# A change to a kernel

A Trainium2 kernel in Tile. Each change is traced through the code before it is run; then its result is given, and at the end why.

## The inputs

From the reference program:

~~~python
D_MODEL = 2048
BATCH = 1
SEQ = 256
DEPTH = 1
DEC_BATCH = 8
DEC_SEQ = 4
PAST_LEN = 2048
PAGE_SIZE = 128
POOL_WINDOWS = (2, 4, 8, 16)
N_POOL_GROUPS = len(POOL_WINDOWS)
POOL_GROUP = D_MODEL // 16
POOL_WIDTH = N_POOL_GROUPS * POOL_GROUP
POOL_BUF = max(POOL_WINDOWS) - 1
CONV_WIDTH = D_MODEL // 2
CONV_K = 3
CONV_BUF = CONV_K - 1
CHUNK = 128
N_SGU_GROUPS = 4
SGU_GROUP = D_MODEL // 16
SGU_WIDTH = N_SGU_GROUPS * SGU_GROUP
N_BRANCH = 3
D_FF = 4 * D_MODEL
N_MOD = 6
EPS = 1e-6
OFF_POOL = 0
OFF_CONV = OFF_POOL + POOL_WIDTH
OFF_SGU = OFF_CONV + 3 * CONV_WIDTH
OFF_GATE = OFF_SGU + 2 * SGU_WIDTH
N_IN = OFF_GATE + N_BRANCH * D_MODEL
kernel_name = "hybrid_pool_conv_sgu_decoder_step"
_drawn_inputs = setup_inputs
def setup_inputs(seed: int = 0) -> dict:
    key = jax.random.key(seed)
    ks = jax.random.split(key, 24)
    f32 = jnp.float32
    nrm = lambda k, shape, s: jax.random.normal(k, shape, f32) * s
    return {
        "x_prompt": nrm(ks[0], (BATCH, SEQ, D_MODEL), 1.0),
        "x_sample": nrm(ks[1], (DEC_BATCH, DEC_SEQ, D_MODEL), 1.0),
        "state_pool": nrm(ks[2], (DEPTH, DEC_BATCH, POOL_BUF, POOL_WIDTH), 1.0),
        "state_conv": nrm(ks[3], (DEPTH, DEC_BATCH, CONV_BUF, CONV_WIDTH), 1.0),
        "c_prompt": nrm(ks[4], (BATCH, D_MODEL), 1.0),
        "c_sample": nrm(ks[5], (DEC_BATCH, D_MODEL), 1.0),
        "norm1": 1.0 + nrm(ks[6], (DEPTH, D_MODEL), 0.05),
        "norm2": 1.0 + nrm(ks[7], (DEPTH, D_MODEL), 0.05),
        "w_ada": nrm(ks[8], (DEPTH, D_MODEL, N_MOD * D_MODEL), 0.5 * D_MODEL ** -0.5),
        "b_ada": nrm(ks[9], (DEPTH, N_MOD * D_MODEL), 0.02),
        "w_in": nrm(ks[10], (DEPTH, D_MODEL, N_IN), D_MODEL ** -0.5),
        "w_pool_grp": nrm(ks[11], (DEPTH, N_POOL_GROUPS, POOL_GROUP, POOL_GROUP), POOL_GROUP ** -0.5),
        "pool_scale": 1.0 + nrm(ks[12], (DEPTH, POOL_WIDTH), 0.1),
        "w_conv": nrm(ks[13], (DEPTH, CONV_K, CONV_WIDTH), CONV_K ** -0.5),
        "sgu_norm": 1.0 + nrm(ks[14], (DEPTH, SGU_WIDTH), 0.05),
        "w_sgu": nrm(ks[15], (DEPTH, N_SGU_GROUPS, CHUNK, CHUNK), CHUNK ** -0.5),
        "b_sgu": 1.0 + nrm(ks[16], (DEPTH, N_SGU_GROUPS, CHUNK), 0.1),
        "w_br_pool": nrm(ks[17], (DEPTH, POOL_WIDTH, D_MODEL), POOL_WIDTH ** -0.5),
        "w_br_conv": nrm(ks[18], (DEPTH, CONV_WIDTH, D_MODEL), CONV_WIDTH ** -0.5),
        "w_br_sgu": nrm(ks[19], (DEPTH, SGU_WIDTH, D_MODEL), SGU_WIDTH ** -0.5),
        "w_out": nrm(ks[20], (DEPTH, D_MODEL, D_MODEL), D_MODEL ** -0.5),
        "w_ff1": nrm(ks[21], (DEPTH, D_MODEL, D_FF), D_MODEL ** -0.5),
        "w_ff2": nrm(ks[22], (DEPTH, D_FF, D_MODEL), D_FF ** -0.5),
        "final_norm": 1.0 + nrm(ks[23], (D_MODEL,), 0.05),
    }
def setup_inputs(seed=0):
    import zlib
    import numpy as np
    out = dict(_drawn_inputs(seed))
    spreads = {}
    factors = {'pool_scale': 3.845, 'b_sgu': 4.886, 'norm2': 3.189}
    for name, (base, spread) in spreads.items():
        noise = np.random.default_rng([zlib.crc32(name.encode()), seed]).standard_normal(out[name].shape)
        drawn = base * np.exp(spread * noise) if base else spread * noise
        out[name] = __import__('jax').numpy.asarray(drawn.astype(out[name].dtype))
    for name, factor in factors.items():
        out[name] = (out[name] * factor).astype(out[name].dtype)
    return out
~~~

## The kernel

This version passes the check below.

~~~python
from contextlib import ExitStack
import concourse.bass as bass
import concourse.tile as tile
from concourse import mybir
from concourse.masks import make_identity
from concourse._compat import with_exitstack
F32 = mybir.dt.float32
F32R = mybir.dt.float32r
AF = mybir.ActivationFunctionType
ALU = mybir.AluOpType
AX = mybir.AxisListType
P = 128
D = 2048
KT = D // P
TP = 256
NS = 8
TS = 4
T = TP + NS * TS
NSEQ = NS + 1
TU = T + NSEQ + 1
EPS = 1e-6
OFF_P, OFF_XC, OFF_BC, OFF_CC, OFF_U, OFF_V, OFF_G = 0, 512, 1536, 2560, 3584, 4096, 4608
SQRT_2_PI = 0.7978845608028654
RAW = 9
LOOK_SPLIT = 3
@with_exitstack
def decoder_step(ctx: ExitStack, tc: tile.TileContext, A: dict, O: dict):
    nc = tc.nc
    V, S, G, PE = nc.vector, nc.scalar, nc.gpsimd, nc.tensor
    const = ctx.enter_context(tc.tile_pool(name="const", bufs=1))
    rawp = ctx.enter_context(tc.tile_pool(name="rawp", bufs=RAW))
    whp = ctx.enter_context(tc.tile_pool(name="whp", bufs=4))
    wlp = ctx.enter_context(tc.tile_pool(name="wlp", bufs=4))
    actp = ctx.enter_context(tc.tile_pool(name="actp", bufs=16))
    gp = ctx.enter_context(tc.tile_pool(name="gp", bufs=11))
    sp = ctx.enter_context(tc.tile_pool(name="sp", bufs=2))
    psA = ctx.enter_context(tc.tile_pool(name="psA", bufs=6, space=bass.MemoryType.PSUM))
    psB = ctx.enter_context(tc.tile_pool(name="psB", bufs=2, space=bass.MemoryType.PSUM))
    def raw(shape=(P, 2, 512)):
        return rawp.tile(list(shape), F32, tag="raw", name="raw")
    def gtile(shape=(P, 4, T)):
        return gp.tile(list(shape), F32, tag="g", name="g")
    def atile(dt=F32R, shape=(P, 4, TU)):
        return actp.tile(list(shape), dt, tag="act", name="act")
    def bankA():
        return psA.tile([P, 512], F32, tag="acc", name="acc")
    def bankB():
        return psB.tile([P, 512], F32, tag="misc", name="misc")
    cc = gtile((P, 2, 256))
    c72 = cc[0:72, 0, :]
    nc.sync.dma_start(out=c72[0:8, :], in_=A["c_prompt"].rearrange("o (i f) -> (o i) f", f=256))
    nc.sync.dma_start(out=c72[8:72, :], in_=A["c_sample"].rearrange("n (i f) -> (n i) f", f=256))
    xs = []
    for tt, (src, rows) in enumerate(((A["x_prompt"][0, 0:128, :], 128), (A["x_prompt"][0, 128:256, :], 128),
                                      (A["x_sample"].rearrange("n t d -> (n t) d"), 32))):
        halves = []
        for hf in range(2):
            t_ = atile(F32, (P, 1024))
            nc.sync.dma_start(out=t_[:rows], in_=src[:, hf * 1024:(hf + 1) * 1024])
            halves.append(t_)
        xs.append((halves, rows))
    vecs = gtile((P, 2, P))
    vecA = vecs[:, 0, :]
    G.dma_start(out=vecA[0:96], in_=A["b_ada"].rearrange("o (r f) -> (o r) f", f=P))
    G.dma_start(out=vecA[96:112], in_=A["norm1"].rearrange("o (r f) -> (o r) f", f=P))
    G.dma_start(out=vecA[112:128], in_=A["norm2"].rearrange("o (r f) -> (o r) f", f=P))
    NB = 44
    vecB = vecs[0:NB, 1, :]
    G.dma_start(out=vecB[0:4], in_=A["pool_scale"].rearrange("o (r f) -> (o r) f", f=P))
    G.dma_start(out=vecB[4:28], in_=A["w_conv"].rearrange("o k (r f) -> (o k r) f", f=P))
    G.dma_start(out=vecB[28:44], in_=A["final_norm"].rearrange("(r f) -> r f", f=P))
    ident = const.tile([P, P], F32, name="ident")
    make_identity(nc, ident)
    ones = const.tile([P, P], F32, name="ones")
    V.memset(ones, 1.0)
    th = cc[0:72, 1, :]
    S.activation(out=th, in_=c72, func=AF.Tanh, scale=0.5)
    V.scalar_tensor_tensor(out=th, in0=th, scalar=1.0, in1=c72, op0=ALU.add, op1=ALU.mult)
    V.tensor_scalar_mul(th, th, 0.5)
    cT = const.tile([P, KT, 32], F32, name="cT")
    V.memset(cT, 0.0)
    cps = bankB()
    for hf in range(2):
        PE.transpose(out=cps[:, hf * 72:hf * 72 + 72], in_=th[:, hf * P:(hf + 1) * P], identity=ident[:72, :72])
    V.tensor_copy(out=cT.rearrange("p (i h) s -> p h i s", h=2)[:, :, :, 0:NSEQ],
                  in_=cps[:, 0:144].rearrange("p (h s i) -> p h i s", h=2, i=8))
    vT = const.tile([P, P + NB], F32, name="vT")
    def prep_vec():
        vps = bankB()
        PE.transpose(out=vps[:, 0:P], in_=vecA, identity=ident)
        PE.transpose(out=vps[:, P:P + NB], in_=vecB, identity=ident[:NB, :NB])
        V.tensor_copy(out=vT, in_=vps[:, 0:P + NB])
    bT, n1T, n2T = vT[:, 0:96], vT[:, 96:112], vT[:, 112:128]
    psT, wcT, fnT = vT[:, 128:132], vT[:, 132:156], vT[:, 156:172]
    H = [None] * 4
    st = {}
    mod = const.tile([P, 6, KT, NSEQ], F32, name="mod")
    def mod_rows(m, k0, n):
        dst = mod[:, m, k0:k0 + n, :]
        V.tensor_tensor(out=dst, in0=dst, in1=bT[:, m * 16 + k0:m * 16 + k0 + n].unsqueeze(2).broadcast_to([P, n, NSEQ]),
                        op=ALU.add)
        if m in (1, 4):
            nT = n1T if m == 1 else n2T
            V.scalar_tensor_tensor(out=dst, in0=dst, scalar=1.0,
                                   in1=nT[:, k0:k0 + n].unsqueeze(2).broadcast_to([P, n, NSEQ]),
                                   op0=ALU.add, op1=ALU.mult)
    class AdaFirst:
        early, fenced = False, -1
        def __init__(self, st, t0, nt, steps):
            self.st, self.t0, self.nt, self.steps = st, t0, nt, steps
            self.nk = 8 // nt
            self.nraw = 2 * len(steps)
        def load(self):
            self.w = {}
            for i in self.steps:
                for m in range(2):
                    w = raw((P, self.nk, self.nt * P))
                    c0 = m * D + self.t0 * P
                    r0 = i * self.nk * P
                    nc.sync.dma_start(out=w, in_=A["w_ada"][0, r0:r0 + self.nk * P, c0:c0 + self.nt * P]
                                      .rearrange("(t p) n -> p t n", p=P))
                    self.w[i, m] = w
        def split(self):
            pass
        def mm(self):
            if self.steps[0] == 0:
                self.st["acc"] = bankB()
            acc = self.st["acc"][:, 0:self.nt * P]
            for s in self.steps:
                for i in range(self.nk):
                    kt = s * self.nk + i
                    for m in range(2):
                        j = 2 * m + i % 2
                        PE.matmul(out=acc[32 * j:32 * j + 32, :], lhsT=cT[:, kt, :], rhs=self.w[s, m][:, i, :],
                                  start=kt < 2, stop=kt >= KT - 2)
            if (self.steps[-1] + 1) * self.nk == KT:
                with tc.high_priority():
                    ev = sp.tile([P, 512], F32, tag="ev", name="ev", bufs=1)
                    S.copy(out=ev[:, 0:self.nt * P], in_=acc)
                    self.finish(ev)
            return []
        def finish(self, ev):
            t0, nt = self.t0, self.nt
            tp = bankB()
            for b in range(nt):
                PE.transpose(out=tp[:, b * P:(b + 1) * P], in_=ev[:, b * P:(b + 1) * P], identity=ident)
            tv = tp[:, 0:nt * P].rearrange("p (b m k s) -> p m b s k", b=nt, m=2, k=2)
            for m in range(2):
                V.tensor_reduce(out=mod[:, m, t0:t0 + nt, :], in_=tv[:, m, :, 0:NSEQ, :], axis=AX.X, op=ALU.add)
                mod_rows(m, t0, nt)
            q, b0 = t0 // 4, t0 % 4
            if H[q] is None:
                H[q] = (atile(), atile())
            st["fence"] = modulated(H[q], X[q], st["bc1"], q, 1, 0, b0, nt)
    def ada_first(t0, nt, per=2):
        s_ = {}
        return [AdaFirst(s_, t0, nt, list(range(i, i + per))) for i in range(0, 2 * nt, per)]
    class Ada:
        early, fenced = False, -1
        def __init__(self, st, m, kts):
            self.st, self.m, self.kts = st, m, kts
            self.nraw = 2 * len(kts)
        def load(self):
            self.w = {}
            for kt in self.kts:
                for hf in range(2):
                    w = raw((P, 1024))
                    c0 = self.m * D + hf * 1024
                    nc.sync.dma_start(out=w, in_=A["w_ada"][0, kt * P:(kt + 1) * P, c0:c0 + 1024])
                    self.w[kt, hf] = w
        def split(self):
            pass
        def mm(self):
            if self.kts[0] == 0:
                self.st["acc"] = bankB()
            acc = self.st["acc"]
            for kt in self.kts:
                for j in range(4):
                    PE.matmul(out=acc[32 * j:32 * j + 32, :], lhsT=cT[:, kt, :],
                              rhs=self.w[kt, j // 2][:, (j % 2) * 512:(j % 2 + 1) * 512],
                              start=kt == 0, stop=kt == KT - 1)
            if self.kts[-1] == KT - 1:
                ev = sp.tile([P, 512], F32, tag="ev", name="ev", bufs=1)
                S.copy(out=ev, in_=acc)
                return [(2, lambda: self.finish(ev))]
            return []
        def finish(self, ev):
            tp = bankB()
            for b in range(4):
                PE.transpose(out=tp[:, b * P:(b + 1) * P], in_=ev[:, b * P:(b + 1) * P], identity=ident)
            m = self.m
            V.tensor_copy(out=mod[:, m, :, :].rearrange("p (q b) s -> p q b s", b=4),
                          in_=tp.rearrange("p (b q s) -> p q b s", b=4, q=4)[:, :, :, 0:NSEQ])
            mod_rows(m, 0, KT)
    class Piece:
        nraw, early, fenced = 1, True, -1
        def __init__(self, st, src, k0, n0, kts, rhs, first, last, done, width=T):
            self.st, self.src, self.k0, self.n0, self.width = st, src, k0, n0, width
            self.kts, self.rhs, self.first, self.last, self.done = kts, rhs, first, last, done
            self.later, self.before, self.block, self.after = False, [], None, lambda: ()
        def load(self):
            self.w = raw()
            nc.sync.dma_start(out=self.w, in_=self.src[self.k0:self.k0 + 256, self.n0:self.n0 + 512]
                              .rearrange("(t p) n -> p t n", p=P))
        def split(self):
            self.wh = whp.tile([P, 2, 512], F32R, tag="wh", name="wh")
            self.wl = wlp.tile([P, 2, 512], F32R, tag="wl", name="wl")
            with ExitStack() as order:
                for ins in self.after():
                    order.enter_context(tc.issue_after(ins))
                S.copy(out=self.wh, in_=self.w)
                V.tensor_sub(out=self.wl, in0=self.w, in1=self.wh.bitcast(F32))
        def products(self, b):
            acc = self.st["acc"][b][:, 0:self.width]
            bs = slice(b * P, (b + 1) * P)
            for i, kt in enumerate(self.kts):
                xh, xl = self.rhs(kt)
                f, l = self.first and i == 0, self.last and i == 1
                PE.matmul(out=acc, lhsT=self.wh[:, i, bs], rhs=xh, start=f, stop=False)
                PE.matmul(out=acc, lhsT=self.wh[:, i, bs], rhs=xl, start=False, stop=False)
                PE.matmul(out=acc, lhsT=self.wl[:, i, bs], rhs=xh, start=False, stop=l)
        def mm(self):
            if self.first:
                self.st["acc"] = [bankA() for _ in range(4)]
            if self.later:
                return []
            for b in range(4):
                for p in self.before + [self]:
                    p.products(b)
                if self.block:
                    self.block(b, self.st["acc"][b][:, 0:self.width])
            if self.last:
                return self.done([a[:, 0:self.width] for a in self.st["acc"]]) or []
            return []
    def group(src, n0, kts, rhs, done, krow0=0, width=T):
        st = {}
        np_ = len(kts) // 2
        return [Piece(st, src, krow0 + i * 256, n0, kts[2 * i:2 * i + 2], rhs, i == 0, i == np_ - 1, done, width)
                for i in range(np_)]
    def chunked(src, n0, rhs, done, chunks):
        part = {}
        last = len(chunks) - 1
        def gather(c):
            def fn(ps):
                if c == 0:
                    part["t"] = atile(F32, (P, 4, T))
                t = part["t"]
                for b in range(4):
                    if c == 0:
                        S.copy(out=t[:, b, :], in_=ps[b])
                    else:
                        V.tensor_add(out=t[:, b, :], in0=ps[b], in1=t[:, b, :])
                if c == last:
                    return done([t[:, b, :] for b in range(4)], t)
            return fn
        return [group(src, n0, list(range(t0, t0 + nt)), rhs, gather(c), krow0=t0 * P)
                for c, (t0, nt) in enumerate(chunks)]
    class Call:
        nraw, early, fenced = 0, False, -1
        def __init__(self, fn, load=None):
            self.fn, self.ld = fn, load
        def load(self):
            if self.ld:
                self.ld()
        def split(self):
            pass
        def mm(self):
            return self.fn() or []
    def drive(items):
        pend = []
        nl = ns = held = 0
        for i, it in enumerate(items):
            while ns < min(len(items), i + LOOK_SPLIT):
                if items[ns].fenced > i:
                    break
                if nl == ns:
                    held += items[nl].nraw
                    items[nl].load()
                    nl += 1
                items[ns].split()
                if items[ns].early:
                    held -= items[ns].nraw
                ns += 1
                while nl < len(items) and held + items[nl].nraw <= RAW:
                    held += items[nl].nraw
                    items[nl].load()
                    nl += 1
            for h in it.mm():
                pend.append([h[0] + 1, h[1]])
            if not it.early:
                held -= it.nraw
            again = True
            for h in pend:
                h[0] -= 1
            while again:
                again = False
                for h in list(pend):
                    if h[0] <= 0:
                        pend.remove(h)
                        for n in h[1]() or []:
                            pend.append([n[0], n[1]])
                        again = True
        while pend:
            h = min(pend, key=lambda z: z[0])
            pend.remove(h)
            for n in h[1]() or []:
                pend.append([n[0] + h[0], n[1]])
    def split_into(hi, lo, src, scale=None):
        if scale is None:
            S.copy(out=hi, in_=src)
            V.tensor_sub(out=lo, in0=src, in1=hi.bitcast(F32))
        else:
            S.mul(out=hi, in_=src, mul=scale)
            V.scalar_tensor_tensor(out=lo, in0=src, scalar=scale, in1=hi.bitcast(F32),
                                   op0=ALU.mult, op1=ALU.subtract)
    def split_act(src, scale=None):
        hi, lo = atile(), atile()
        split_into(hi[:, :, 0:T], lo[:, :, 0:T], src, scale)
        return hi, lo
    def rstd_of(out, parts, n, name):
        v = sp.tile([P, out.shape[1]], F32, tag=name + "v", name=name + "v", bufs=1)
        t = sp.tile([P, out.shape[1]], F32, tag=name + "t", name=name + "t", bufs=1)
        V.memset(v, 1.0)
        for rows, c0, c1, src in parts:
            V.tensor_scalar(out=v[:rows, c0:c1], in0=src, scalar1=1.0 / n, scalar2=EPS, op0=ALU.mult, op1=ALU.add)
        S.activation(out=t, in_=v, func=AF.Sqrt)
        V.reciprocal(out=out, in_=t)
        V.scalar_tensor_tensor(out=t, in0=out, scalar=-0.5, in1=out, op0=ALU.mult, op1=ALU.mult)
        V.tensor_mul(out=t, in0=t, in1=v)
        V.scalar_tensor_tensor(out=out, in0=t, scalar=1.5, in1=out, op0=ALU.add, op1=ALU.mult)
    TILES = ((0, 128), (128, 128), (256, 32))
    def bcast_rstd(rstd, bank):
        ps = bank()
        for t_, (c0, n) in enumerate(TILES):
            dg = sp.tile([P, P], F32, tag="diag", name="diag")
            V.tensor_scalar_mul(dg[:n, :n], ident[:n, :n], rstd[:n, t_:t_ + 1])
            PE.matmul(out=ps[:, c0:c0 + n], lhsT=ones[:n, :], rhs=dg[:n, :n], start=True, stop=True)
        bc = sp.tile([P, T], F32, tag="rbc", name="rbc", bufs=1)
        S.copy(out=bc, in_=ps[:, 0:T])
        return bc
    def modulated(dst, x, bc, q, ms, mh, b0=0, n=4):
        hi, lo = dst[0][:, b0:b0 + n, 0:T], dst[1][:, b0:b0 + n, 0:T]
        t, x = gtile()[:, 0:n, :], x[:, b0:b0 + n, :]
        k0 = 4 * q + b0
        def per_seq(m):
            return mod[:, m, k0:k0 + n, 1:NSEQ].unsqueeze(3).broadcast_to([P, n, NS, TS])
        for b in range(n):
            V.scalar_tensor_tensor(out=t[:, b, 0:TP], in0=x[:, b, 0:TP], scalar=mod[:, ms, k0 + b, 0:1],
                                   in1=bc[:, 0:TP], op0=ALU.mult, op1=ALU.mult)
        ts_ = t[:, :, TP:T]
        V.tensor_tensor(out=ts_, in0=x[:, :, TP:T], in1=bc[:, TP:T].unsqueeze(1).broadcast_to([P, n, NS * TS]),
                        op=ALU.mult)
        t4 = ts_.rearrange("p b (n i) -> p b n i", i=TS)
        V.tensor_tensor(out=t4, in0=t4, in1=per_seq(ms), op=ALU.mult)
        V.tensor_tensor(out=t4, in0=t4, in1=per_seq(mh), op=ALU.add)
        for b in range(n):
            S.activation(out=hi[:, b, 0:TP], in_=t[:, b, 0:TP], func=AF.Identity, bias=mod[:, mh, k0 + b, 0:1])
        after_act = S.copy(out=hi[:, :, TP:T], in_=ts_)
        for b in range(n):
            V.scalar_tensor_tensor(out=lo[:, b, 0:TP], in0=t[:, b, 0:TP], scalar=mod[:, mh, k0 + b, 0:1],
                                   in1=hi[:, b, 0:TP].bitcast(F32), op0=ALU.add, op1=ALU.subtract)
        after_vec = V.tensor_sub(out=lo[:, :, TP:T], in0=ts_, in1=hi[:, :, TP:T].bitcast(F32))
        return after_act.ins, after_vec.ins
    def residual(x, q, b, ps, mg, eng=None):
        kt = 4 * q + b
        V.scalar_tensor_tensor(out=x[:, b, 0:TP], in0=ps[:, 0:TP], scalar=mod[:, mg, kt, 0:1],
                               in1=x[:, b, 0:TP], op0=ALU.mult, op1=ALU.add)
        t = sp.tile([P, NS * TS], F32, tag="rt", name="rt", bufs=2)
        V.tensor_tensor(out=t.rearrange("p (n i) -> p n i", i=TS), in0=ps[:, TP:T].rearrange("p (n i) -> p n i", i=TS),
                        in1=mod[:, mg, kt, 1:NSEQ].unsqueeze(2).broadcast_to([P, NS, TS]), op=ALU.mult)
        (eng or G).tensor_add(out=x[:, b, TP:T], in0=x[:, b, TP:T], in1=t)
    X = [gtile() for _ in range(4)]
    def prep_x():
        junk = gtile((P, 1024))
        ssx = const.tile([P, 3, 2], F32, name="ssx")
        V.memset(ssx, 1.0)
        for tt, (halves, rows) in enumerate(xs):
            for hf in range(2):
                S.activation(out=junk[:rows], in_=halves[hf][:rows], func=AF.Square,
                             accum_out=ssx[:rows, tt, hf:hf + 1])
        for b in range(KT):
            acc = bankA()
            for tt, (halves, rows) in enumerate(xs):
                PE.transpose(out=acc[:, tt * P:tt * P + rows],
                             in_=halves[b // 8][:rows, (b % 8) * P:(b % 8 + 1) * P], identity=ident[:rows, :rows])
            (V.tensor_copy if b % 2 else S.copy)(out=X[b // 4][:, b % 4, :], in_=acc[:, 0:T])
        ss1 = const.tile([P, 3], F32, name="ss1")
        V.tensor_reduce(out=ss1, in_=ssx, axis=AX.X, op=ALU.add)
        r1 = const.tile([P, 3], F32, name="r1")
        rstd_of(r1, [(P, 0, 3, ss1)], D, "n1")
        st["bc1"] = bcast_rstd(r1, bankA)
    def rhs_of(parts, width=T):
        def rhs(kt):
            hi, lo = parts[kt // 4]
            return hi[:, kt % 4, 0:width], lo[:, kt % 4, 0:width]
        return rhs
    wgp = const.tile([P, 4, P], F32, name="wgp")
    sgn = const.tile([P, 512], F32, name="sgn")
    bsg = const.tile([P, 4, P], F32, name="bsg")
    sgT = const.tile([P, 4, P], F32, name="sgT")
    bd = const.tile([32, 4, 32], F32, name="bd")
    rc = const.tile([P, 15], F32, name="rc")
    spT = const.tile([P, 4, 120], F32, name="spT")
    scT = const.tile([P, 8, 16], F32, name="scT")
    def load_consts():
        wsg = st["wsg"] = gtile((P, 4, P))
        nc.sync.dma_start(out=wsg, in_=A["w_sgu"][0].rearrange("g i j -> i g j"))
        st["stp"] = gtile((P, 512))
        nc.sync.dma_start(out=st["stp"][0:120], in_=A["state_pool"][0].rearrange("n k f -> (n k) f"))
        st["stc"] = gtile((P, 1024))
        nc.sync.dma_start(out=st["stc"][0:16], in_=A["state_conv"][0].rearrange("n k f -> (n k) f"))
        nc.sync.dma_start(out=sgn, in_=A["sgu_norm"].broadcast_to([P, 512]))
        nc.sync.dma_start(out=wgp, in_=A["w_pool_grp"][0].rearrange("g c d -> c g d"))
        nc.sync.dma_start(out=bsg.rearrange("p g i -> p (g i)"),
                    in_=A["b_sgu"].rearrange("o g i -> o (g i)").broadcast_to([P, 512]))
    def mask_consts():
        wsg = st["wsg"]
        G.affine_select(out=wsg, in_=wsg, compare_op=ALU.is_ge, fill=0.0, base=0, pattern=[[0, 4], [-1, P]],
                        channel_multiplier=1)
        G.memset(bd, 0.0)
        for t_ in range(15):
            G.memset(rc[:, t_:t_ + 1], 1.0 / (t_ + 1))
        nc.sync.dma_start(out=O["new_pool_sample"][0, :, 0:11, :], in_=A["state_pool"][0, :, 4:15, :])
    def prep_sgu():
        tp = bankB()
        for g in range(4):
            PE.transpose(out=tp[:, g * P:(g + 1) * P], in_=st["wsg"][:, g, :], identity=ident)
        V.tensor_copy(out=sgT.rearrange("p g i -> p (g i)"), in_=tp)
        for n in range(NS):
            G.dma_start(out=bd[4 * n:4 * n + 4, :, 4 * n:4 * n + 4], in_=sgT[0:4, :, 0:4])
    def prep_states():
        stp, stc = st["stp"], st["stc"]
        tp = bankB()
        for g in range(4):
            PE.transpose(out=tp[:, g * 120:(g + 1) * 120], in_=stp[0:120, g * P:(g + 1) * P], identity=ident[:120, :120])
        V.tensor_copy(out=spT.rearrange("p g r -> p (g r)"), in_=tp[:, 0:480])
        tp = bankB()
        for b in range(8):
            PE.transpose(out=tp[:, b * 16:(b + 1) * 16], in_=stc[0:16, b * P:(b + 1) * P], identity=ident[:16, :16])
        V.tensor_copy(out=scT.rearrange("p g r -> p (g r)"), in_=tp[:, 0:128])
    rhs_h = rhs_of(H)
    w_in = A["w_in"][0]
    K16 = list(range(KT))
    BR = [None] * 4
    def gelu2(v):
        t = gtile()
        S.activation(out=t, in_=v, func=AF.Square)
        V.tensor_scalar(out=t, in0=t, scalar1=0.044715, scalar2=1.0, op0=ALU.mult, op1=ALU.add)
        V.tensor_mul(out=t, in0=t, in1=v)
        S.activation(out=t, in_=t, func=AF.Tanh, scale=SQRT_2_PI)
        V.scalar_tensor_tensor(out=v, in0=t, scalar=1.0, in1=v, op0=ALU.add, op1=ALU.mult)
        return v
    def done_v(ps, t):
        st["gv"] = gelu2(t)
        return [(4, v_norm)]
    def v_norm():
        ss = const.tile([P, 3], F32, name="ssv")
        V.memset(ss, 1.0)
        rv = const.tile([P, 3], F32, name="rv")
        st["vt"] = [gtile((P, 512)), gtile((P, 512)), gtile((P, 512))]
        junk = gtile((P, 512))
        for tt, (c0, n) in enumerate(TILES):
            tp = bankB()
            for b in range(4):
                PE.transpose(out=tp[:n, b * P:(b + 1) * P], in_=st["gv"][:, b, c0:c0 + n], identity=ident)
            vt = st["vt"][tt]
            V.tensor_copy(out=vt[:n], in_=tp[:n])
            S.activation(out=junk[:n], in_=vt[:n], func=AF.Square, scale=0.5, accum_out=ss[:n, tt:tt + 1])
        rstd_of(rv, [(P, 0, 3, ss)], 512, "nv")
        V.tensor_scalar_mul(rv, rv, 0.5)
        for tt, (c0, n) in enumerate(TILES):
            vt = st["vt"][tt]
            V.scalar_tensor_tensor(out=vt[:n], in0=vt[:n], scalar=rv[:n, tt:tt + 1], in1=sgn[:n],
                                   op0=ALU.mult, op1=ALU.mult)
        G.dma_start(out=O["new_v_prompt"][0, 0], in_=st["vt"][1])
        G.dma_start(out=O["new_v_sample"][0].rearrange("n t f -> (n t) f"), in_=st["vt"][2][0:32])
        return [(3, spatial)]
    def spatial():
        sg = gtile()
        st["sg"] = sg
        vt = st["vt"]
        for g in range(4):
            gs = slice(g * P, (g + 1) * P)
            ps = bankB()
            for k in range(2):
                PE.matmul(out=ps[:, k * P:(k + 1) * P], lhsT=vt[k][:, gs], rhs=sgT[:, g, :], start=True, stop=True)
            PE.matmul(out=ps[:, TP:T], lhsT=vt[2][0:32, gs], rhs=bd[:, g, :], start=True, stop=True)
            V.tensor_tensor(out=sg[:, g, 0:TP].rearrange("p (k i) -> p k i", k=2),
                            in0=ps[:, 0:TP].rearrange("p (k i) -> p k i", k=2),
                            in1=bsg[:, g, :].unsqueeze(1).broadcast_to([P, 2, P]), op=ALU.add)
            V.tensor_tensor(out=sg[:, g, TP:T].rearrange("p (n i) -> p n i", i=TS),
                            in0=ps[:, TP:T].rearrange("p (n i) -> p n i", i=TS),
                            in1=bsg[:, g, 0:TS].unsqueeze(1).broadcast_to([P, NS, TS]), op=ALU.add)
    def done_u(ps, t):
        gu = gelu2(t)
        V.scalar_tensor_tensor(out=gu, in0=gu, scalar=0.5, in1=st["sg"], op0=ALU.mult, op1=ALU.mult)
        BR[3] = split_act(gu)
    WP = 15 + TP + NS * 19
    def done_p(ps, _):
        fs, ws = [], []
        for h in range(2):
            f = gtile((P, 2, WP))
            V.memset(f[:, :, 0:15], 0.0)
            for i in range(2):
                g = 2 * h + i
                S.copy(out=f[:, i, 15:15 + TP], in_=ps[g][:, 0:TP])
                fsam = f[:, i, 15 + TP:WP].rearrange("p (n k) -> p n k", k=19)
                S.copy(out=fsam[:, :, 15:19], in_=ps[g][:, TP:T].rearrange("p (n i) -> p n i", i=TS))
                G.tensor_copy(out=fsam[:, :, 0:15], in_=spT[:, g, :].rearrange("p (n k) -> p n k", k=15))
            fs.append(f)
        tail = gtile((P, 4, 47))
        for g in range(4):
            f = fs[g // 2][:, g % 2, :]
            G.tensor_copy(out=tail[:, g, 0:15], in_=f[:, TP:TP + 15])
            G.tensor_copy(out=tail[:, g, 15:47].rearrange("p (n i) -> p n i", i=TS),
                          in_=f[:, 15 + TP:WP].rearrange("p (n k) -> p n k", k=19)[:, :, 15:19])
        lad = gtile((P, 2, WP))
        for g in range(4):
            f = fs[g // 2][:, g % 2, :]
            if g % 2 == 0:
                ws.append(gtile((P, 2, WP)))
            cur, off = f, 0
            for s in range(g + 1):
                sh = 1 << s
                nxt = ws[g // 2][:, g % 2, :] if s == g else lad[:, s % 2, :]
                off += sh
                G.tensor_add(out=nxt[:, off:WP], in0=cur[:, off:WP], in1=cur[:, off - sh:WP - sh])
                cur = nxt
        st["ptail"], st["pf"], st["pw"] = tail, fs, ws
        return [(6, pool_diff)]
    def pool_diff():
        d = gtile()
        st["pd"] = d
        for g in range(4):
            f, cur = st["pf"][g // 2][:, g % 2, :], st["pw"][g // 2][:, g % 2, :]
            w = 2 << g
            V.scalar_tensor_tensor(out=d[:, g, 0:TP], in0=cur[:, 15:15 + TP], scalar=1.0 / w, in1=f[:, 15:15 + TP],
                                   op0=ALU.mult, op1=ALU.subtract)
            m = sp.tile([P, 15], F32, tag="edge", name="edge")
            V.tensor_mul(out=m[:, 0:w - 1], in0=cur[:, 15:15 + w - 1], in1=rc[:, 0:w - 1])
            V.tensor_sub(out=d[:, g, 0:w - 1], in0=m[:, 0:w - 1], in1=f[:, 15:15 + w - 1])
            sv = cur[:, 15 + TP:WP].rearrange("p (n k) -> p n k", k=19)[:, :, 15:19]
            fv = f[:, 15 + TP:WP].rearrange("p (n k) -> p n k", k=19)[:, :, 15:19]
            V.scalar_tensor_tensor(out=d[:, g, TP:T].rearrange("p (n i) -> p n i", i=TS), in0=sv, scalar=1.0 / w,
                                   in1=fv, op0=ALU.mult, op1=ALU.subtract)
        return [(2, pool_mm)]
    def pool_mm():
        y = gtile()
        for g in range(4):
            ps = bankB()
            PE.matmul(out=ps[:, 0:T], lhsT=wgp[:, g, :], rhs=st["pd"][:, g, :], start=True, stop=True)
            V.tensor_scalar_mul(y[:, g, :], ps[:, 0:T], psT[:, g:g + 1])
        BR[0] = split_act(y)
        tp = bankB()
        for g in range(4):
            PE.transpose(out=tp[0:47, g * P:(g + 1) * P], in_=st["ptail"][:, g, :], identity=ident)
        o = gtile((P, 512))
        S.copy(out=o[0:47], in_=tp[0:47])
        G.dma_start(out=O["new_pool_prompt"][0, 0], in_=o[0:15])
        for n in range(NS):
            G.dma_start(out=O["new_pool_sample"][0, n, 11:15, :], in_=o[15 + 4 * n:19 + 4 * n])
    WC = 2 + TP + NS * 6
    def done_xc(ps, t):
        st["xc"] = t
    def done_cc(h):
        def done(ps, _):
            z = gtile((P, 4, WC))
            zs = z[:, :, 2 + TP:WC].rearrange("p b (n k) -> p b n k", k=6)
            V.memset(z[:, :, 0:2], 0.0)
            for b in range(4):
                G.tensor_copy(out=zs[:, b, :, 0:2], in_=scT[:, 4 * h + b, :].rearrange("p (n k) -> p n k", k=2))
                V.tensor_mul(out=z[:, b, 2:2 + TP], in0=ps[b][:, 0:TP], in1=st["xc"][:, b, 0:TP])
                V.tensor_mul(out=zs[:, b, :, 2:6], in0=ps[b][:, TP:T].rearrange("p (n i) -> p n i", i=TS),
                             in1=st["xc"][:, b, TP:T].rearrange("p (n i) -> p n i", i=TS))
            cv = gtile((P, 4, WC))
            L = WC - 2
            for b in range(4):
                wk = [wcT[:, k * 8 + 4 * h + b:k * 8 + 4 * h + b + 1] for k in range(3)]
                S.mul(out=cv[:, b, 0:L], in_=z[:, b, 0:L], mul=wk[0])
                V.scalar_tensor_tensor(out=cv[:, b, 0:L], in0=z[:, b, 1:1 + L], scalar=wk[1], in1=cv[:, b, 0:L],
                                       op0=ALU.mult, op1=ALU.add)
                V.scalar_tensor_tensor(out=cv[:, b, 0:L], in0=z[:, b, 2:2 + L], scalar=wk[2], in1=cv[:, b, 0:L],
                                       op0=ALU.mult, op1=ALU.add)
            st["cv", h] = cv
            zt = sp.tile([P, 4, 18], F32, tag="zt", name="zt", bufs=1)
            G.tensor_copy(out=zt[:, :, 0:2], in_=z[:, :, TP:TP + 2])
            for b in range(4):
                G.tensor_copy(out=zt[:, b, 2:18].rearrange("p (n k) -> p n k", k=2), in_=zs[:, b, :, 4:6])
            return [(4, lambda: conv_tail(h, zt))]
        return done
    def conv_tail(h, zt):
        tp = bankB()
        for b in range(4):
            PE.transpose(out=tp[0:18, b * P:(b + 1) * P], in_=zt[:, b, :], identity=ident)
        o = gtile((P, 512))
        S.copy(out=o[0:18], in_=tp[0:18])
        hs = slice(h * 512, (h + 1) * 512)
        G.dma_start(out=O["new_conv_prompt"][0, 0, :, hs], in_=o[0:2])
        G.dma_start(out=O["new_conv_sample"][0, :, :, hs].rearrange("n k f -> (n k) f"), in_=o[2:18])
    def done_bc(h):
        def done(ps, _=None):
            cv = st["cv", h]
            cs = cv[:, :, TP:WC - 2 + 0].rearrange("p b (n k) -> p b n k", k=6)
            y = gtile()
            for b in range(4):
                V.tensor_mul(out=y[:, b, 0:TP], in0=ps[b][:, 0:TP], in1=cv[:, b, 0:TP])
                V.tensor_mul(out=y[:, b, TP:T].rearrange("p (n i) -> p n i", i=TS),
                             in0=ps[b][:, TP:T].rearrange("p (n i) -> p n i", i=TS), in1=cs[:, b, :, 2:6])
            BR[1 + h] = split_act(y)
        return done
    M = [None] * 4
    MH = [None] * 4
    def done_gate(ps):
        t = gtile()
        for b in range(4):
            S.activation(out=t[:, b, :], in_=ps[b], func=AF.Tanh, scale=0.5)
        st["gate"] = t
    def done_br(j, b3):
        def done(ps):
            t = st["gate"]
            if b3 == 0:
                M[j] = gtile()
            for b in range(4):
                dst = M[j] if b3 == 0 else t
                V.scalar_tensor_tensor(out=dst[:, b, :], in0=t[:, b, :], scalar=1.0, in1=ps[b],
                                       op0=ALU.add, op1=ALU.mult)
            if b3:
                G.tensor_add(out=M[j], in0=M[j], in1=t)
        return done
    def split_merged(q):
        MH[q] = split_act(M[q], 0.5)
    sq_acc = const.tile([P, T], F32, name="sq_acc")
    def add_squares(q):
        sq = gtile()
        S.activation(out=sq, in_=X[q], func=AF.Square)
        G.tensor_add(out=sq[:, 0:2, :], in0=sq[:, 0:2, :], in1=sq[:, 2:4, :])
        if q == 0:
            G.tensor_add(out=sq_acc, in0=sq[:, 0, :], in1=sq[:, 1, :])
        else:
            G.tensor_add(out=sq[:, 0, :], in0=sq[:, 0, :], in1=sq[:, 1, :])
            G.tensor_add(out=sq_acc, in0=sq_acc, in1=sq[:, 0, :])
    def done_out(q):
        def done(ps):
            for b in range(4):
                residual(X[q], q, b, ps[b], 2)
            scaled(q)
            add_squares(q)
        return done
    def sum_squares(name, more=None):
        ps = bankB()
        for t_, (c0, n) in enumerate(TILES):
            PE.matmul(out=ps[:n, t_:t_ + 1], lhsT=sq_acc[:, c0:c0 + n], rhs=ones[:, 0:1], start=True, stop=more is None)
            if more is not None:
                PE.matmul(out=ps[:n, t_:t_ + 1], lhsT=more[:, c0:c0 + n], rhs=ones[:, 0:1], start=False, stop=True)
        r = const.tile([P, 3], F32, name=name + "r")
        rstd_of(r, [(P, 0, 2, ps[:, 0:2]), (32, 2, 3, ps[0:32, 2:3])], D, name)
        return r
    H2 = [None] * 4
    U = [None] * 4
    def scaled(q):
        t = gtile((P, 4, TU))
        for b in range(4):
            V.tensor_scalar_mul(t[:, b, 0:TP], X[q][:, b, 0:TP], mod[:, 4, 4 * q + b, 0:1])
        V.tensor_tensor(out=t[:, :, TP:T].rearrange("p b (n i) -> p b n i", i=TS),
                        in0=X[q][:, :, TP:T].rearrange("p b (n i) -> p b n i", i=TS),
                        in1=mod[:, 4, 4 * q:4 * q + 4, 1:NSEQ].unsqueeze(3).broadcast_to([P, 4, NS, TS]), op=ALU.mult)
        G.tensor_copy(out=t[:, :, T:T + NSEQ], in_=mod[:, 3, 4 * q:4 * q + 4, :])
        G.memset(t[:, :, T + NSEQ:TU], 0.0)
        U[q] = (atile(), atile())
        split_into(U[q][0], U[q][1], t)
    def norm2_a():
        st["r2"] = sum_squares("n2")
    def norm2_b():
        st["bc2"] = bcast_rstd(st["r2"], bankB)
    def norm2_c(q):
        def fn():
            H2[q] = (atile(), atile())
            modulated(H2[q], X[q], st["bc2"], q, 4, 3)
        return fn
    F = [None] * 4
    R = [None] * 2
    def done_ff1(i):
        def done(ps):
            r = gtile()
            for b in range(4):
                S.activation(out=r[:, b, :], in_=ps[b], func=AF.Relu)
            V.tensor_mul(out=r, in0=r, in1=r)
            F[i] = split_act(r)
        return done
    def done_ff1_scaled(i):
        def done(ps):
            r = gtile()
            sh = sp.tile([P, 4, NSEQ], F32, tag="shc", name="shc", bufs=1)
            for b in range(4):
                V.tensor_mul(out=r[:, b, :], in0=ps[b][:, 0:T], in1=st["bc2"])
                V.tensor_copy(out=sh[:, b, :], in_=ps[b][:, T:T + NSEQ])
            rs = r[:, :, TP:T].rearrange("p b (n i) -> p b n i", i=TS)
            V.tensor_tensor(out=rs, in0=rs, in1=sh[:, :, 1:NSEQ].unsqueeze(3).broadcast_to([P, 4, NS, TS]), op=ALU.add)
            for b in range(4):
                S.activation(out=r[:, b, 0:TP], in_=r[:, b, 0:TP], func=AF.Relu, bias=sh[:, b, 0:1])
            S.activation(out=r[:, :, TP:T], in_=r[:, :, TP:T], func=AF.Relu)
            V.tensor_mul(out=r, in0=r, in1=r)
            R[i] = r
        return done
    def split_scaled():
        for i in range(2):
            F[i] = split_act(R[i])
    Y = [[None] * 2 for _ in range(3)]
    def done_ff2(q4, j):
        def done(ps):
            for b in range(4):
                residual(X[j], j, b, ps[b], 5)
            if q4 < 3:
                return
            add_squares(j)
            xf = gtile()
            for b in range(4):
                S.mul(out=xf[:, b, :], in_=X[j][:, b, :], mul=fnT[:, 4 * j + b:4 * j + b + 1])
            def out_t():
                for t_, (c0, n) in enumerate(TILES):
                    tp = bankB()
                    for b in range(4):
                        PE.transpose(out=tp[:n, b * P:(b + 1) * P], in_=xf[:, b, c0:c0 + n], identity=ident)
                    if j % 2 == 0:
                        Y[t_][j // 2] = atile(F32, (P, 1024))
                    (V.tensor_copy if t_ % 2 else S.copy)(out=Y[t_][j // 2][:n, (j % 2) * 512:(j % 2 + 1) * 512],
                                                          in_=tp[:n])
            return [(3, out_t)]
        return done
    def last_group(pieces):
        o = {}
        def transposes(b):
            for t_, (c0, n) in enumerate(TILES):
                PE.transpose(out=o["tp"][t_][:n, b * P:(b + 1) * P], in_=o["xf"][:, b, c0:c0 + n], identity=ident)
        def block(b, ps):
            if b == 0:
                o["tp"] = [bankA(), bankA(), bankB()]
                o["xf"], o["sq"] = gtile(), gtile()
            else:
                transposes(b - 1)
            x = X[3][:, b, :]
            residual(X[3], 3, b, ps, 5, V if b == 3 else G)
            S.activation(out=o["sq"][:, b, :], in_=x, func=AF.Square)
            if b < 3:
                G.tensor_add(out=sq_acc, in0=sq_acc, in1=o["sq"][:, b, :])
                S.mul(out=o["xf"][:, b, :], in_=x, mul=fnT[:, 12 + b:13 + b])
            else:
                V.tensor_scalar_mul(o["xf"][:, b, :], x, fnT[:, 12 + b:13 + b])
        def done(ps):
            r = sum_squares("n3", o["sq"][:, 3, :])
            transposes(3)
            dst = (O["y_prompt"][0, 0:128, :], O["y_prompt"][0, 128:256, :],
                   O["y_sample"].rearrange("n t d -> (n t) d"))
            def store(t_, hf):
                nc.sync.dma_start(out=dst[t_][:, hf * 1024:(hf + 1) * 1024], in_=Y[t_][hf][:TILES[t_][1]])
            def scale(eng, t_, hf, c0=0, src=None):
                n = TILES[t_][1]
                y = Y[t_][hf][:n, c0:c0 + 512] if hf else Y[t_][hf][:n]
                eng.tensor_scalar_mul(y, y if src is None else src[:n], r[:n, t_:t_ + 1])
            class ActMul:
                @staticmethod
                def tensor_scalar_mul(out, in_, m):
                    S.mul(out=out, in_=in_, mul=m)
            scale(V, 0, 0)
            store(0, 0)
            scale(ActMul, 1, 0)
            store(1, 0)
            for e, t_ in ((V, 0), (ActMul, 1), (V, 2)):
                scale(e, t_, 1, 512, o["tp"][t_])
                scale(e, t_, 1)
                store(t_, 1)
            scale(V, 2, 0)
            store(2, 0)
        for p in pieces[4:7]:
            p.later = True
        pieces[7].before, pieces[7].block, pieces[7].done = pieces[4:7], block, done
        return pieces
    def interleave(main, extra, tail):
        out, n, done = [], len(main) - tail, 0
        for i, x in enumerate(main):
            while done < len(extra) and done * n <= i * len(extra):
                out.append(extra[done])
                done += 1
            out.append(x)
        return out + extra[done:]
    chunks = [(0, 2), (2, 2), (4, 2), (6, 2), (8, 4), (12, 4)]
    first = [(OFF_V, done_v), (OFF_XC, done_xc), (OFF_CC, done_cc(0)), (OFF_BC, done_bc(0)), (OFF_U, done_u),
             (OFF_P, done_p), (OFF_XC + 512, done_xc), (OFF_CC + 512, done_cc(1))]
    first = [chunked(w_in, n0, rhs_h, dn, chunks) for n0, dn in first]
    a0 = ada_first(*chunks[0], per=1)
    fill = []
    for m in (2, 3, 4, 5):
        s_ = {}
        fill += [Ada(s_, m, [kt, kt + 1]) for kt in range(0, KT, 2)]
    items = [Call(prep_x)] + a0[0:2] + [Call(prep_vec)] + a0[2:]
    for c in range(len(chunks)):
        ps_ = [x for g_ in first for x in g_[c]]
        ex = ada_first(*chunks[c + 1]) if c + 1 < len(chunks) else fill[0:4]
        mix = interleave(ps_, ex, 2)
        if c == 3:
            mix = mix[:4] + [Call(mask_consts, load_consts)] + mix[4:]
        if c == 4:
            mix = mix[:4] + [Call(prep_states)] + mix[4:8] + [Call(prep_sgu)] + mix[8:]
        items += mix
    main = []
    main += group(w_in, OFF_BC + 512, K16, rhs_h, done_bc(1))
    brw = (A["w_br_pool"][0], A["w_br_conv"][0], A["w_br_sgu"][0])
    brk = ([0, 1, 2, 3], list(range(4, 12)), list(range(12, 16)))
    rhs_br = rhs_of(BR)
    for j in range(4):
        for b3 in range(3):
            main += group(w_in, OFF_G + b3 * D + j * 512, K16, rhs_h, done_gate)
            if j == 3 and b3 == 2:
                main.append(Call(lambda: [split_merged(q) for q in range(3)] and None))
            main += group(brw[b3], j * 512, brk[b3], rhs_br, done_br(j, b3))
    main.append(Call(lambda: split_merged(3)))
    rhs_m = rhs_of(MH)
    for q in range(4):
        main += group(A["w_out"][0], q * 512, K16, rhs_m, done_out(q))
    items += interleave(main[:-27], fill[4:24], 2)
    rhs_u, rhs_h2, rhs_f = rhs_of(U, TU), rhs_of(H2), rhs_of(F)
    w1, w2 = A["w_ff1"][0], A["w_ff2"][0]
    g0 = group(w1, 0, K16, rhs_u, done_ff1_scaled(0), width=TU)
    g1 = group(w1, 512, K16, rhs_u, done_ff1_scaled(1), width=TU)
    g2 = group(w1, 1024, K16, rhs_h2, done_ff1(2))
    g3 = group(w1, 1536, K16, rhs_h2, done_ff1(3))
    mlp = g0[0:3] + [Call(norm2_a)] + g0[3:5] + [Call(norm2_b)] + g0[5:]
    for q in range(4):
        mlp += [g1[2 * q], Call(norm2_c(q)), g1[2 * q + 1]]
    mlp += g2[0:1] + [Call(split_scaled)] + g2[1:] + g3
    items += interleave(main[-27:] + mlp, fill[24:], 4)
    for q4 in range(4):
        if q4:
            for i in range(4):
                items += group(w1, q4 * D + i * 512, K16, rhs_h2, done_ff1(i))
        for j in range(4):
            g_ = group(w2, j * 512, K16, rhs_f, done_ff2(q4, j), krow0=q4 * D)
            items += last_group(g_) if q4 == 3 and j == 3 else g_
    f = max(i for i, it in enumerate(items) if isinstance(it, AdaFirst) and it.t0 == 0)
    for it in [it for it in items if isinstance(it, Piece)][:3]:
        it.fenced, it.after = f + 1, lambda: st["fence"]
    drive(items)
_INS = ["x_prompt", "x_sample", "state_pool", "state_conv", "c_prompt", "c_sample", "norm1", "norm2", "w_ada",
        "b_ada", "w_in", "w_pool_grp", "pool_scale", "w_conv", "sgu_norm", "w_sgu", "b_sgu", "w_br_pool",
        "w_br_conv", "w_br_sgu", "w_out", "w_ff1", "w_ff2", "final_norm"]
_OUTS = [("y_prompt", (1, 256, 2048)), ("y_sample", (8, 4, 2048)), ("new_pool_prompt", (1, 1, 15, 512)),
         ("new_conv_prompt", (1, 1, 2, 1024)), ("new_v_prompt", (1, 1, 128, 512)),
         ("new_pool_sample", (1, 8, 15, 512)), ("new_conv_sample", (1, 8, 2, 1024)),
         ("new_v_sample", (1, 8, 4, 512))]
def kernel(**inputs):
    import numpy as _np
    import concourse.bacc as _bacc
    import concourse.tile as _tile
    from concourse import mybir as _mybir
    from concourse.bass_utils import run_bass_kernel_spmd as _run
    nc = _bacc.Bacc("TRN2", target_bir_lowering=False, num_devices=1, dynamic_dma_scratch_size=4096)
    arrays, ins, outs = {}, {}, {}
    for name in _INS:
        a = _np.ascontiguousarray(inputs[name])
        arrays[f"in_{name}"] = a
        ins[name] = nc.dram_tensor(f"in_{name}", a.shape, _mybir.dt.from_np(a.dtype), kind="ExternalInput").ap()
    for name, shape in _OUTS:
        outs[name] = nc.dram_tensor(f"out_{name}", shape, _mybir.dt.float32, kind="ExternalOutput").ap()
    with _tile.TileContext(nc) as tc:
        decoder_step(tc, ins, outs)
    r = _run(nc, [arrays], core_ids=[0])
    return tuple(r.results[0][f"out_{name}"] for name, _ in _OUTS)
~~~

## The check

Each version is built for the chip and then run in the instruction-level simulator with its race detector on. The run must end, and the outputs must be finite and agree with the reference within bounds. A version can fail by a data race, a semaphore race, a deadlock, NaN or inf, wrong values, a read of memory that it has not written, or a refusal by the build. The simulator fills memory that was never written with NaN and refuses most reads of bytes that still belong to an earlier tile. Tile gives a tile its slot at its first write; tiles of one tag take their slots in the order in which the code first writes them, while other ready work may be reordered; a deadlock over slots is found when the kernel is built. The race detector takes semaphore waits and drains, with what follows from them, as order. Queue order serves between TensorE's matmuls and transposes, except in the row-tile case below; on another engine it does not order a compute instruction's write after an earlier compute instruction's read, whatever the distance. It also counts as data races, when nothing orders them, two engines on one PSUM bank and 32-partition quadrant, reads included; two matmuls from different row tiles of one tiling mode into one bank and quadrant; and two Pool instructions in which different Q7 cores both read or both write the same 16 partitions, the cores being counted from each operand's start partition. A wait on an engine's compute instruction covers its earlier compute instructions. Most reads of SBUF or PSUM bytes last written under another tensor's name are refused, padding included.

## Change 1, to the kernel above

~~~diff
--- before.py
+++ after.py
@@ -270,7 +270,7 @@
         pend = []
         nl = ns = held = 0
         for i, it in enumerate(items):
-            while ns < min(len(items), i + LOOK_SPLIT):
+            while ns < len(items) and (ns <= i or sum(z.early for z in items[i:ns]) < LOOK_SPLIT):
                 if items[ns].fenced > i:
                     break
                 if nl == ns:
@@ -527,7 +527,7 @@
                 G.tensor_add(out=nxt[:, off:WP], in0=cur[:, off:WP], in1=cur[:, off - sh:WP - sh])
                 cur = nxt
         st["ptail"], st["pf"], st["pw"] = tail, fs, ws
-        return [(6, pool_diff)]
+        return [(12, pool_diff)]
     def pool_diff():
         d = gtile()
         st["pd"] = d
@@ -543,7 +543,7 @@
             fv = f[:, 15 + TP:WP].rearrange("p (n k) -> p n k", k=19)[:, :, 15:19]
             V.scalar_tensor_tensor(out=d[:, g, TP:T].rearrange("p (n i) -> p n i", i=TS), in0=sv, scalar=1.0 / w,
                                    in1=fv, op0=ALU.mult, op1=ALU.subtract)
-        return [(2, pool_mm)]
+        return [(4, pool_mm)]
     def pool_mm():
         y = gtile()
         for g in range(4):
@@ -572,22 +572,20 @@
                 V.tensor_mul(out=z[:, b, 2:2 + TP], in0=ps[b][:, 0:TP], in1=st["xc"][:, b, 0:TP])
                 V.tensor_mul(out=zs[:, b, :, 2:6], in0=ps[b][:, TP:T].rearrange("p (n i) -> p n i", i=TS),
                              in1=st["xc"][:, b, TP:T].rearrange("p (n i) -> p n i", i=TS))
-            cv = gtile((P, 4, WC))
-            L = WC - 2
-            for b in range(4):
-                wk = [wcT[:, k * 8 + 4 * h + b:k * 8 + 4 * h + b + 1] for k in range(3)]
-                S.mul(out=cv[:, b, 0:L], in_=z[:, b, 0:L], mul=wk[0])
-                V.scalar_tensor_tensor(out=cv[:, b, 0:L], in0=z[:, b, 1:1 + L], scalar=wk[1], in1=cv[:, b, 0:L],
-                                       op0=ALU.mult, op1=ALU.add)
-                V.scalar_tensor_tensor(out=cv[:, b, 0:L], in0=z[:, b, 2:2 + L], scalar=wk[2], in1=cv[:, b, 0:L],
-                                       op0=ALU.mult, op1=ALU.add)
-            st["cv", h] = cv
             zt = sp.tile([P, 4, 18], F32, tag="zt", name="zt", bufs=1)
             G.tensor_copy(out=zt[:, :, 0:2], in_=z[:, :, TP:TP + 2])
             for b in range(4):
                 G.tensor_copy(out=zt[:, b, 2:18].rearrange("p (n k) -> p n k", k=2), in_=zs[:, b, :, 4:6])
-            return [(4, lambda: conv_tail(h, zt))]
+            st["cv", h] = gtile((P, 4, WC))
+            return [(1 + b, lambda b=b: conv_block(h, z, b)) for b in range(4)] + [(6, lambda: conv_tail(h, zt))]
         return done
+    def conv_block(h, z, b):
+        cv, L = st["cv", h][:, b, :], WC - 2
+        wk = [wcT[:, k * 8 + 4 * h + b:k * 8 + 4 * h + b + 1] for k in range(3)]
+        S.mul(out=cv[:, 0:L], in_=z[:, b, 0:L], mul=wk[0])
+        for k in (1, 2):
+            V.scalar_tensor_tensor(out=cv[:, 0:L], in0=z[:, b, k:k + L], scalar=wk[k], in1=cv[:, 0:L],
+                                   op0=ALU.mult, op1=ALU.add)
     def conv_tail(h, zt):
         tp = bankB()
         for b in range(4):
~~~

### Trace

1. The diff, hunk by hunk.
 - `drive`: the look-ahead test changes from `ns < i + LOOK_SPLIT` to fewer than 3 `early` items in `items[i:ns]`. It touches tags `raw` (9 slots), `wh` and `wl` (4 each), and the time at which `load()` of each item is traced.
 - `done_p`: delay of `pool_diff` 6 to 12. It holds `pf` (2), `pw` (2) and `ptail` (1) of tag `g` longer.
 - `pool_diff`: delay of `pool_mm` 2 to 4. It holds `pd` and `ptail`.
 - `done_cc`: the convolution leaves the function. `st["cv", h]` is only declared there. `conv_block` b is queued with delay 1 + b, and `conv_tail` moves from 4 to 6. It touches `z`, `cv` and `zt`.
 - `conv_block`: the same three operations on one block of `cv`, shape [P, WC], columns 0:L.

2. Look-ahead at the start. Items are 0 `prep_x`, 1, 2 `a0`, 3 `prep_vec`, 4, 5 `a0`, 6 AdaFirst (`raw` 4), and 7, 8, 9 the first Pieces. At i = 0 no item is early, so `ns` runs on to 7, where `fenced` = 6 > 0 breaks. Items 1, 2, 4 and 5 hold 8 raw tiles, and item 6 is then loaded by `nl == ns`, giving `held` = 12 against 9 slots. Does this close a cycle? Raw tiles 9, 10 and 11 (from 0) wait for the matmuls of items 1 and 2. Those read `cT` and raw tiles 0 to 3, all loaded earlier, and nothing from item 6. The loads wait and then go, so there is no cycle.

3. The fence. At i = 6, `st["fence"]` has been set by `finish` in item 5, and only then does `split` of item 7 call `self.after()`. `held` is 4 at that point. Splits of 7, 8 and 9 follow, and the early count reaches 3. The order edges point to instructions already traced. This closes.

4. `wh` and `wl`. The window holds at most 3 unsplit-to-used Pieces, counting item i. In the last group pieces 4, 5 and 6 are `later`, and piece 7 is the fourth, with none after it: 4 tiles for 4 slots. This closes.

5. Raw in a dense stretch, chunk 3. With 8 Pieces and 4 AdaFirst, the test `done * 6 <= i * 4` gives e p0 p1 e p2 e p3 p4 e p5 p6 p7. The window p1 e p2 e p3 holds 8 for the two e, plus 1 for a forced Piece, which is 9. This fits.

6. The delay arithmetic in `drive`. A returned n is stored as n + 1 and decremented once in the same trip. It therefore runs after the `mm()` of the n-th following item. `conv_block` 0 comes after item +1, block 1 after +2, block 2 after +3 and block 3 after +4.

7. Who reads `cv`? `done_bc(h)` does: `V.tensor_mul(out=y[:, b, 0:TP], in0=ps[b][:, 0:TP], in1=cv[:, b, 0:TP])` for b = 0..3, and `cs[:, b, :, 2:6]`. For h = 0 it is the done of the `OFF_BC` group, next after `OFF_CC` in `first`. How many items lie between them?
 Chunk 5 is (12, 4): `np_` = 2 Pieces per group, 16 Pieces, extras `fill[0:4]`, n = 14. Extras enter where `done * 14 <= i * 4`: before Piece 0, 4 (14 <= 16), 7 (28 <= 28) and 11 (42 <= 44). No Call is inserted at c = 5. Pieces by group are V 0, 1; XC 2, 3; CC 4, 5; BC 6, 7; U 8, 9; P 10, 11.
 The order around it is p4, p5, p6, e, p7, p8.

8. By hand from p5. `mm()` of p5 ends in `gather(5)`, c == last, and `done_cc(0)` writes `z` and `zt`, declares `cv`, and queues the blocks.
 - p6 is +1: `conv_block(0, z, 0)` is traced afterwards, which is the first write of `cv` and gives it its slot.
 - e is +2: block 1 is traced afterwards. (`spatial` also falls due here.)
 - p7 is +3: its `mm()` runs `self.done(...)` inside, before the `pend` loop. `done_bc(0)` reads `cv[:, 0]` and `cv[:, 1]`, which are written, and then `cv[:, 2, 0:TP]` and `cv[:, 3, 0:TP]`, which no traced line has written.
 - After the `mm()` of p7 block 2 is traced, and block 3 after p8.
 So blocks 2 and 3 are written only after their reader.

9. Can Tile turn that around? Dependencies follow the traced accesses. The read precedes the write, so block 2's `S.mul` is ordered after the read (a write after a read). No edge makes the read wait for the data. The two written blocks cover other columns, b * WC onward for b = 0 and 1, and do not reach b = 2.

10. What lies in those bytes? Tag `g` has 11 slots, and by chunk 5 far more than 11 tiles have been used (every `modulated` takes one). The slot of `cv` therefore very probably held an earlier tile. In either case the bytes were never written under the name of this `cv`: foreign bytes are refused, and untouched bytes are unwritten memory. Neither is a plain finite difference, because the read itself is stopped.

11. The h = 1 case. `done_cc(1)` comes at p15. `OFF_BC + 512` is a full `group` of 8 Pieces, so its done is at least 8 items later, and all four blocks (+4) are traced by then. This closes for h = 1 only.

12. Could the build stop first for lack of `g` slots? Around p5 to p7 the live tiles are X 4, `vt` 3, `z`, `cv` and `sg`, 10 at the peak. Once `spatial` has read `vt`, `y` leaves X 4, `z`, `cv`, `sg`, `y`.
 After p11, `fs` 2, `tail`, `lad` and `ws` 2 with X 4 make 10. `lad` goes when the Pool ladder ends, leaving 9. At p15 `z` and `cv` bring 11, which fits.
 `conv_tail` at +6 takes its `o` after the blocks have read `z` for the last time at +4: 9 + `cv` + `o` = 11. `pool_diff` at +12 adds `d` after `o` can be drained by its stores: 9 + `cv` + `d` = 11.
 `y` of `done_bc(1)` also waits only on readers that need no new `g` tile. No cycle appears.

13. Operands of `conv_block`: `z[:, b, k:k + L]` with k = 2 ends at WC, inside the tile. `wk[k]` is a [P, 1] scalar, and everything is in SBUF. The `zt` reads touch only `z`, which is complete in `done_cc`. `st["pf"]`, `st["pw"]` and `BR[0]` with the longer delays: `pool_mm` falls 16 items after p11. The first reader of `BR[0]` follows the 8 Pieces of BC and 8 gate Pieces, so at least 4 + 16 items after p11. This closes.

14. Weighing. The look-ahead, the fence, the slots and the pool delays close. The read of `cv[:, 2]` and `cv[:, 3]` in `done_bc(0)` before `conv_block` 2 and 3 is fixed by the traced order and occurs on every schedule. It is expected to fail as a read of bytes that `cv` has not written, in the multiplication for b = 2. The small remaining doubt is whether it is reported as NaN in place of the refusal.

Verdict before the run: it reads memory that it has not written, or goes out of bounds (chance of passing: 2 in 100).

### Result

The version read memory that it had not written, or went out of bounds.

~~~text
RuntimeError: Attempt to read data for sbuf tensor g_2891 (id: 331) accessed memory that's potentially conflicting with
  - g_2393 (line 42, id: 276)
~~~

## Trying a fix

Step 8 found it: `done_bc(0)` reads `cv` blocks 2 and 3 before they are traced. Tensor `g_2891` is likely that `cv`, and `g_2393` the slot's earlier tile, as step 10 expected. All four blocks must be queued within +2, before p7.

~~~diff
--- before.py
+++ after.py
@@ -578,5 +578,5 @@
                 G.tensor_copy(out=zt[:, b, 2:18].rearrange("p (n k) -> p n k", k=2), in_=zs[:, b, :, 4:6])
             st["cv", h] = gtile((P, 4, WC))
-            return [(1 + b, lambda b=b: conv_block(h, z, b)) for b in range(4)] + [(6, lambda: conv_tail(h, zt))]
+            return [(1 + b // 2, lambda b=b: conv_block(h, z, b)) for b in range(4)] + [(6, lambda: conv_tail(h, zt))]
         return done
     def conv_block(h, z, b):
~~~

Blocks 0 and 1 now follow p6, and blocks 2 and 3 follow the filler item before p7, so `done_bc(0)` finds all of `cv` written. The first write of `cv` keeps its place among the `g` tiles, and `z` is released sooner, so the slot counts do not rise. The failing version was already built and reached the simulator. What remains is a second fault hidden behind this read, such as one from the longer pool delays or the look-ahead. Chance of passing: 90 in 100.

The patched version passed the check.

The run confirms that tracing all four blocks before `done_bc(0)` cures the fault; it was not run on a chip. The patch keeps the work out of `done_cc`, but gives up one block per item, for h = 1 as well, which had room. Blocks 2 and 3 fall due after the filler item, so the order for h = 0 rests on that item standing between p6 and p7.

## Why change 1 failed

The rule comes from the check's description: most reads of bytes last written under another tensor's name are refused. In the kernel before the change the same reads were safe, because all of `cv` was computed inside `done_cc`. A chip would be harmed too: by the code, the product would take old bytes into `BR[1]`, since nothing computes those blocks before the read (not run).

The trace in hindsight. Steps 7 and 8 decided it. Recounted, both hold, as does `spatial` after the `Ada` item.

Step 5 lists chunk 3 without the inserted `Call(mask_consts, load_consts)`, which has `nraw` 0, so its 9 stands.

The "very probably" of step 10 and the doubt of step 14 are settled: the slot held an earlier tile, and the read was refused, not reported as NaN. That no slot cycle arises (steps 2 to 5 and 12) the build of the failing version had already shown; the patched version keeps the new look-ahead, the pool delays and the +6 of `conv_tail`, so its pass supports step 13 too. Block timing differs there for both h, so that pass does not support step 11's +4 for h = 1.

To carry over. When work is moved from a callback into delayed steps, count in the real interleaved item order where the first reader's callback runs, for every instance: here h = 1 had at least 8 items of room and h = 0 only 3. In this `drive`, work due in the reader's own trip is traced after a reader that runs inside `mm()`.
